# A change to a kernel

A Trainium2 kernel in raw Bass. Each change is traced through the code before it is run; then its result is given, and at the end why.

## The inputs

From the reference program:

~~~python
D_MODEL = 1024
BATCH = 1
SEQ = 512
DEPTH = 2
DEC_BATCH = 8
DEC_SEQ = 8
PAST_LEN = 1024
PAGE_SIZE = 128
N_A = DEPTH // 2
N_B = DEPTH - N_A
A_HEADS = 8
A_DK = 128
A_DV = 128
A_QK = A_HEADS * A_DK
A_VD = A_HEADS * A_DV
QKV_W = 2 * A_QK + A_VD
A_IN = QKV_W + A_VD + 2 * A_HEADS
A_CONV = 4
A_CHUNK = 64
B_HEADS = 8
B_DH = 64
B_VD = 2 * B_DH
B_QD = 2 * B_HEADS * B_DH
B_KVD = B_QD + B_HEADS * B_VD
ROPE_THETA = 10000.0
Q_BLOCK = 128
D_FF = 2816
F_CONV = 3
EPS = 1e-6
kernel_name = 'yoco_gdn_diffattn_convffn_step'
_drawn_inputs = setup_inputs
def setup_inputs(seed: int = 0) -> dict:
    key = jax.random.key(seed)
    ks = iter(jax.random.split(key, 40))
    f32 = jnp.float32
    def nrm(shape, scale):
        return jax.random.normal(next(ks), shape, f32) * scale
    def gain(shape):
        return 1.0 + nrm(shape, 0.02)
    n_pages = PAST_LEN // PAGE_SIZE
    n_used = DEC_BATCH * n_pages
    n_pool = n_used + max(n_used // 4, 1)
    page_table = jax.random.permutation(next(ks), n_pool)[:n_used].reshape(
        DEC_BATCH, n_pages).astype(jnp.int32)
    A = jax.random.uniform(next(ks), (N_A, A_HEADS), f32, 1.0, 16.0)
    dt = jnp.exp(jax.random.uniform(next(ks), (N_A, A_HEADS), f32, math.log(1e-3), math.log(1e-1)))
    return {
        'x_prompt': nrm((BATCH, SEQ, D_MODEL), 1.0),
        'x_sample': nrm((DEC_BATCH, DEC_SEQ, D_MODEL), 1.0),
        'state_delta': nrm((N_A, DEC_BATCH, A_HEADS, A_DK, A_DV), 0.1),
        'state_dconv': nrm((N_A, DEC_BATCH, A_CONV - 1, QKV_W), 1.0),
        'state_fconv': nrm((DEPTH, DEC_BATCH, F_CONV - 1, D_FF), 1.0),
        'cache_k': nrm((n_pool, PAGE_SIZE, 2 * B_HEADS, B_DH), 1.0),
        'cache_v': nrm((n_pool, PAGE_SIZE, B_HEADS, B_VD), 1.0),
        'page_table': page_table,
        'a_norm': gain((N_A, D_MODEL)),
        'a_w_in': nrm((N_A, D_MODEL, A_IN), D_MODEL ** -0.5),
        'a_conv_w': nrm((N_A, A_CONV, QKV_W), A_CONV ** -0.5),
        'a_A_log': jnp.log(A),
        'a_dt_bias': dt + jnp.log(-jnp.expm1(-dt)),
        'a_o_gain': gain((N_A, A_DV)),
        'a_w_out': nrm((N_A, A_VD, D_MODEL), A_VD ** -0.5),
        'kv_norm': gain((D_MODEL,)),
        'w_kv': nrm((D_MODEL, B_KVD), D_MODEL ** -0.5),
        'b_norm': gain((N_B, D_MODEL)),
        'b_w_q': nrm((N_B, D_MODEL, B_QD), D_MODEL ** -0.5),
        'b_lambda': nrm((N_B, 4, B_DH), 0.1),
        'b_subln': gain((N_B, B_VD)),
        'b_w_out': nrm((N_B, B_HEADS * B_VD, D_MODEL), (B_HEADS * B_VD) ** -0.5),
        'f_norm': gain((DEPTH, D_MODEL)),
        'f_w_up': nrm((DEPTH, D_MODEL, 2 * D_FF), D_MODEL ** -0.5),
        'f_conv_w': nrm((DEPTH, F_CONV, D_FF), F_CONV ** -0.5),
        'f_w_down': nrm((DEPTH, D_FF, D_MODEL), D_FF ** -0.5),
        'final_norm': gain((D_MODEL,)),
    }
def setup_inputs(seed=0):
    import zlib
    import numpy as np
    out = dict(_drawn_inputs(seed))
    spreads = {}
    factors = {'a_o_gain': 3.75, 'kv_norm': 2.85, 'b_norm': 5.566, 'b_subln': 6.295, 'final_norm': 2.79}
    for name, (base, spread) in spreads.items():
        noise = np.random.default_rng([zlib.crc32(name.encode()), seed]).standard_normal(out[name].shape)
        drawn = base * np.exp(spread * noise) if base else spread * noise
        out[name] = __import__('jax').numpy.asarray(drawn.astype(out[name].dtype))
    for name, factor in factors.items():
        out[name] = (out[name] * factor).astype(out[name].dtype)
    return out
~~~

## The kernel

This version passes the check below. Parts that the changes do not touch are left out, as marked.

~~~python
from contextlib import ExitStack
import concourse.bass as bass
from concourse import mybir
F32 = mybir.dt.float32
FR = mybir.dt.float32r
I32 = mybir.dt.int32
BF = mybir.dt.bfloat16
ALU = mybir.AluOpType
ACT = mybir.ActivationFunctionType
AX = mybir.AxisListType
P = 128
D = 1024
KB = D // P
SEQ = 512
NS = 8
TS = 8
ST = NS * TS
T = SEQ + ST
HALF = T // 2
TD = T + ST
NT = SEQ // P
# ... lines 22 to 32 left out
KRING = 4
EPS = 1e-6
LAM_INIT = 0.8 - 0.6 * 0.7408182206817179
SA = CA - 1 + TS
SF = CF - 1 + TS
LA = SEQ + CA - 1 + NS * SA
LF = SEQ + CF - 1 + NS * SF
RA = NS * (CA - 1) + CA
RF = NS * (CF - 1) + CF
TA = (NS + 1) * (CA - 1)
# ... lines 43 to 49 stand in the diff
C_CAUSAL = 1424
C_NEW = 1552
C_COS = 2064
C_SIN = 2384
C_MAP = 2704
C_END = 2706
O_BASE = 16512
O_HT = 0
O_ACC = O_HT + KB * T
O_SQ = O_ACC + T
O_RB = O_SQ + T
O_C = O_RB + T
O_SM = O_C + 2720
O_S = O_SM + 1100
O_NT = O_S + H * P
# ... lines 65 to 67 left out
def yoco_step(nc, io):
# ... lines 69 to 75 left out
    with ctx:
# ... lines 77 to 86 left out
        PS = ctx.enter_context(nc.psum_tensor("PS", [P, 8, 512], F32))
# ... lines 88 to 100 left out
        def at(off, *shape):
            n = size(shape)
            return shaped(place(off, n, F32), shape)
# ... lines 104 to 115 left out
        acc, sq, rb = at(O_ACC, T), at(O_SQ, T), at(O_RB, T)
        C = at(O_C, C_END)
        ident, ones = C[:, C_ID:C_ID + P], C[:, C_ONE:C_ONE + P]
        S = at(O_S, H, P)
# ... lines 120 to 188 left out
        X = at(oq, NT + 1, D)
# ... lines 190 to 201 left out
        gB = at(O_NT, 16, 512)
        gA = at(O_NT + 16 * 512, 16, 512)
# ... lines 204 to 209 left out
        junk = [at(O_RB, 512), at(o + 6 * KB * P, 512)]
# ... lines 211 to 225 left out
        QT = at(o, H, T); OT = at(o, H, T); ol = at_r(o, H, T)
# ... lines 227 to 247 left out
        hsq, hrb, sqs = at(O_SQ, SEQ), at(O_RB, SEQ), at(O_NT, H, ST)
# ... lines 249 to 283 left out
        gpe = [sem("gpe0"), sem("gpe1")]
        gdv = [sem("gdv0"), sem("gdv1")]
        gac = [sem("gac0"), sem("gac1")]
# ... lines 287 to 311 left out
        def one_of(i, n=1):
            return slice(i * n, (i + 1) * n) if isinstance(i, int) else bass.ds(i * n, n)
# ... lines 314 to 317 left out
        def bc(v, n):
            return v.unsqueeze(2).to_broadcast([v.shape[0], v.shape[1], n])
        def bu(v, n):
            return v.unsqueeze(1).to_broadcast([v.shape[0], n, v.shape[1]])
        def u4(v):
            return v.rearrange("p (u c) -> p u c", u=4)
        class Chain:
            def __init__(self, eng, s):
                self.eng, self.s, self.n, self.off = eng, s, 0, 0
            def link(self, ins):
                self.n += 1
                ins.then_inc(self.s, 1)
                self.eng.wait_ge(self.s, self.off + self.n)
            def enter(self, off):
                self.off, self.at = off, self.n
# ... lines 333 to 340 stand in the diff
            return sum(1 for x in rounds if x <= r)
        def turns(groups):
            if len(groups) == 1:
                return [(r, groups[0]) for r in range(1, ROUNDS + 1)]
            first, second = groups
            order = [(1, first), (1, second), (2, first)]
            for r in range(3, ROUNDS + 1):
# ... lines 348 to 355 stand in the diff
        def only(kind, u, i):
            return qkvT[:, H + 4 * kind + i, u * P:(u + 1) * P]
# ... lines 358 to 363 stand in the diff
            for s, n in ((cm_evac, 2), (siluA, 2), (tailA_done, 2), (up_act, 2), (up_tail, 2), (act_lo, 2), (dn_ev, 4), (d_o, 1),
                         (psc, 4), (pex, 4), (pam, 4), (pat, 4), (pae, 4), (ppv, 4), (poe, 4)):
                sp.sem_inc(s, n)
            with nc.allow_non_contiguous_dma(reason="small rows"):
                sp.dma_start(C[:, 0:C_PROMPT], consts[:, 0:C_PROMPT]).then_inc(ld_c, 16)
                sp.dma_start(X[:, 0:NT, :], x_prompt[0].rearrange("(t p) d -> p t d", p=P)).then_inc(ld_x, 16)
                sp.dma_start(X[0:ST, NT, :], x_sample.rearrange("s t d -> (s t) d")).then_inc(ld_x, 16)
                w_in = a_w_in[0].rearrange("(k p) n -> p k n", p=P)
                for n in range(2):
                    sp.dma_start(inW.raw[n], w_in[:, :, n * P:(n + 1) * P]).then_inc(ld_in[n], 16)
                sp.dma_start(C[:, C_PROMPT:C_END], consts[:, C_PROMPT:C_END]).then_inc(ld_pt, 16)
                sp.dma_start(alog, a_A_log[0:1].to_broadcast([P, H])).then_inc(ld_pt, 16)
                sp.dma_start(dtb, a_dt_bias[0:1].to_broadcast([P, H])).then_inc(ld_pt, 16)
                sp.dma_start(lamv.rearrange("p a b -> p (a b)"),
                             b_lambda.rearrange("n a b -> n (a b)").to_broadcast([P, 256])).then_inc(ld_pt, 16)
# ... lines 379 to 382 left out
            def stream(w, slots, sems, iters, done, base, started=False):
                if not started:
                    first_two(w, slots, sems)
                with sp.Fori(1, iters) as i:
# ... lines 387 to 401 left out
            sp.wait_ge(gdv[1], NT * len(R_DVE))
            sp.wait_ge(gac[1], NT * len(R_ACT))
# ... lines 404 to 429 left out
            def ffn(l):
# ... lines 431 to 443 left out
                for p in range(3):
                    b0, nb = FB[p], NB[p]
                    with sp.Fori(0 if p else 1, nb // 2) as i:
# ... lines 447 to 452 left out
                    with sp.Fori(0, 2) as i:
# ... lines 454 to 461 left out
            def conv_tails(l, src, c0, c1):
                sp.dma_start(p_fconv[l, 0][:, c0:c1], src[0:CF - 1, 0:c1 - c0]).then_inc(out_rows, 16)
                sp.dma_start(s_fconv[l].rearrange("s r c -> (s r) c")[:, c0:c1], src[CF - 1:TF, 0:c1 - c0]).then_inc(out_rows, 16)
# ... lines 465 to 467 left out
            def out_kv(n):
                c = n % 2
                for t in range(NT + 1):
                    rows = P if t < NT else ST
                    m = 5 * c + t
                    if n < 2:
                        sp.wait_ge(rope_done, m + 1)
                        src, s = tok[m % 2][0:rows, :], out_k[m % 2]
                        kd, sd = p_k, s_k
                    else:
                        sp.wait_ge(v_done, m + 1)
                        src, s = (Vp[:, t, c * 512:(c + 1) * 512] if t < NT else Vn[0:ST, c * 512:(c + 1) * 512]), out_s
                        kd, sd = p_v, s_v
                    dst = (kd[0].rearrange("t h d -> t (h d)")[t * P:(t + 1) * P, c * 512:(c + 1) * 512] if t < NT
                           else sd.rearrange("s t h d -> (s t) (h d)")[:, c * 512:(c + 1) * 512])
                    sp.dma_start(dst, src).then_inc(s, 16)
# ... lines 484 to 502 left out
            def k_page(s, j, dyn):
                page(cache_k, Kr[:, j % KRING], ld_kp[j], bass.ds(NPG * s + j, 1) if dyn else slice(NPG * s + j, NPG * s + j + 1),
                     k_tr if dyn or s or j >= KRING else None, 2 * NPG * s + (2 * (j - KRING) + 2))
            def v_page(s, j):
                page(cache_v, Vr[:, j], ld_vp[j], slice(NPG * s + j, NPG * s + j + 1))
# ... lines 508 to 521 left out
            with sp.Fori(1, NS - 1) as p:
# ... lines 523 to 530 left out
            sp.dma_start(gfin, final_norm.unsqueeze(0).to_broadcast([P, D])).then_inc(ld_pt, 16)
            ffn(1)
            for t in range(NT + 1):
# ... lines 534 to 538 left out
                dst = y_prompt[0, t * P:(t + 1) * P, :] if t < NT else y_sample.rearrange("s t d -> (s t) d")
                sp.dma_start(dst, ytok[t][0:rows, :]).then_inc(out_y[t % 2], 16)
# ... lines 541 to 547 left out
        def _(pe):
            def mm(out, lhsT, rhs, start=True, stop=True):
                return nc.tensor.matmul(out, lhsT, rhs, start=start, stop=stop)
            def tr(out, in_, n=P):
                return nc.tensor.transpose(out, in_, ident[0:n, 0:n])
# ... lines 553 to 558 left out
            for m in range(KB):
# ... lines 560 to 562 left out
                for t in range(NT):
                    tr(PS[:, b, t * P:(t + 1) * P], X[:, t, m * P:(m + 1) * P])
                tr(PS[:, b + 1, 0:ST], X[0:ST, NT, m * P:(m + 1) * P], ST).then_inc(xt_done, 1)
# ... lines 566 to 586 left out
            def channels3(n2, w, wbase, h, l, base, heads=False, first=0, sums=False):
                with pe.Fori(first, n2) as i:
                    for n in range(2):
                        pe.wait_ge(w_lo, 2 * i + (wbase + n + 1))
                        pe.wait_ge(cm_evac, base + 2 * i + (n + 1))
                        for f in range(2):
                            c = slice(f * HALF, (f + 1) * HALF)
# ... lines 594 to 611 left out
            def up(l, p):
                with pe.Fori(0, NB[p] // 2) as i:
                    for j in range(2):
# ... lines 615 to 617 left out
                        for v in range(2):
# ... lines 619 to 622 left out
                            for h in range(2):
                                c = slice(h * HALF, (h + 1) * HALF)
# ... lines 625 to 630 left out
            def down(l, p):
                nb = NB[p]
                def partial(n, ks):
                    for h in range(2):
                        c = slice(h * HALF, (h + 1) * HALF)
# ... lines 636 to 639 left out
                with pe.Fori(0, 2) as i:
# ... lines 641 to 692 left out
            def turn_out(c, g, src, bank):
                pe.wait_ge(f_sc, 2 * c + g + 1)
                for u in range(4):
                    last = tr(PS[:, bank, u * P:(u + 1) * P], src[:, u, :])
# ... lines 697 to 707 left out
            def delta(groups, it, sample, done=None):
                def before(g, r):
                    for s, rounds in ((gdv[g], R_DVE), (gac[g], R_ACT)):
                        if r in rounds:
                            pe.wait_ge(s, len(rounds) * it + upto(rounds, r))
                for r, g in turns(groups):
                    G = gA if g == 0 else gB
                    b = [4 * g + n for n in range(4)]
                    if r == 1:
                        pe.wait_ge(stgA[g], 2 * it + 2)
                        pe.wait_ge(stgP[g], 2 * it + 2)
                        if done is not None:
                            pe.wait_ge(gdv[g], len(R_DVE) * it)
                    else:
                        before(g, r - 1)
                    def sl(s, u):
                        return G[:, s, u * P:(u + 1) * P]
                    def bk(n, u):
                        return PS[:, b[n], u * P:(u + 1) * P]
                    if r == 1:
                        mm(PS[:, b[1], :], ones, G[:, GX, :])
                        for u in range(4):
                            tr(bk(2, u), sl(KS, u))
                        for u in range(4):
                            last = tr(bk(3, u), sl(VS, u))
                    elif r == 2:
                        for u in range(4):
                            last = tr(bk(0, u), sl(KH, u))
                    elif r == 3:
                        for u in range(4):
                            mm(bk(1, u), sl(QS, u), sl(KHT, u))
                        for u in range(4):
                            last = mm(bk(2, u), sl(KHT, u), sl(KHT, u))
                    elif r == 4:
                        for u in range(4):
# ... lines 743 to 768 stand in the diff
                        for u in range(4):
                            mm(bk(2, u), sl(RR, u), sl(PT, u))
                        for u in range(4):
                            last = tr(bk(3, u), sl(PT, u))
                    elif r == 10:
                        for u in range(4):
                            mm(bk(0, u), sl(NTT, u), sl(NN, u))
                        for u in range(4):
                            last = mm(bk(1, u), sl(NN, u), sl(NTT, u))
                    elif r == 11:
                        for u in range(4):
                            mm(bk(2, u), sl(N2, u), sl(YY, u))
                        for u in range(4):
                            last = mm(bk(3, u), sl(N2T, u), sl(N2, u))
                    elif r == 12:
                        for u in range(4):
                            last = mm(bk(0, u), sl(N4, u), sl(YY, u))
                    elif r == 13:
                        for u in range(4):
                            last = mm(bk(1, u), sl(DI, u), sl(YY, u))
                    elif r == 14 and not sample:
                        if done is not None:
                            pe.wait_ge(f_z, 2 * done + g + 1)
                        for u in range(4):
                            mm(bk(2, u), sl(KHT, u), S[:, 4 * g + u, :])
                        for u in range(4):
                            last = mm(bk(3, u), sl(QS, u), S[:, 4 * g + u, :])
                    elif r == 14:
                        pe.wait_ge(ld_ss, 16 * 8)
                        pe.wait_ge(s_only, 1)
                        for u in range(4):
                            for kind in range(2):
                                for i in range(4):
                                    for j in range(4):
                                        c = slice(32 * j, 32 * j + 32)
                                        last = mm(PS[c, 2 + kind, u * P:(u + 1) * P], only(kind, u, i)[:, c],
                                                  SS[:, u, 4 * j + i, :], i == 0, i == 3)
                    elif r == 15:
                        for u in range(4):
                            last = mm(bk(0, u), sl(TT, u), sl(ZZ, u))
                    elif r == 16:
                        for u in range(4):
                            last = mm(bk(1, u), sl(ATT, u), sl(VN, u))
                        if not sample:
                            for u in range(4):
                                last = mm(bk(2, u), sl(KD, u), sl(VN, u))
                    last.then_inc(gpe[g], 1)
                    if g == groups[-1]:
                        if r == 12 and done is not None:
                            for gg in range(2):
                                if sample:
                                    turn_out(done, gg, raw_out(done, gg), 4 + gg)
                                else:
                                    turn_out(done, gg, u4((gB if gg else gA)[:, KS, :]), 4 * gg + 3)
                        if sample and r <= 13:
                            if r == 1:
                                pe.wait_ge(xl_ready, X_Z + 6)
                            out_piece(r - 1)
                            if r == 13:
                                out_piece(13)
                        elif sample and r < 16:
# ... lines 830 to 837 stand in the diff
            delta((0,), NT, True, NT - 1)
            def state(n):
                u, c = n // 2, 2 * (n % 2)
                pe.wait_ge(s_vexp, u + 1)
                if n == 1:
                    pe.wait_ge(cm_evac, M_WO[0] + 2)
                if n >= 2:
                    pe.wait_ge(s_upd, n - 1)
                for a in range(c, c + 2):
                    r = slice(32 * a, 32 * a + 32)
                    last = mm(PS[:, 4 + a, :], gA[r, KD, u * P:(u + 1) * P],
# ... lines 849 to 853 left out
            pe.wait_ge(gdv[0], (NT + 1) * len(R_DVE))
            turn_out(NT, 0, u4(gA[:, OO, :]), 3)
# ... lines 856 to 896 left out
            def kv_steps(n, h, t, ks):
                c = slice(t * P, (t + 1) * P)
# ... lines 899 to 947 left out
            def prompt_scores(p, qt):
# ... lines 949 to 957 left out
                for m in range(2):
                    r = slice(64 * m, 64 * m + 64)
# ... lines 960 to 1050 left out
            def first_tile(n, f, ks):
                c = slice(f * HALF, (f + 1) * HALF)
# ... lines 1053 to 1106 left out
        def _(dve):
# ... lines 1108 to 1110 left out
            def copy(out, in_):
                return V.tensor_copy(out, in_)
            def tt(out, a, b, op):
                return V.tensor_tensor(out, a, b, op)
# ... lines 1115 to 1153 left out
            link(tt(sp1, sp1, bu(dtb, NT + 1), ALU.add))
            V.scalar_tensor_tensor(sp2, sp1, -1.0, sp1, ALU.mult, ALU.max).then_inc(ab_x, 1)
            dve.wait_ge(ab_exp, 1)
            link(V.tensor_scalar(beta, beta, 1.0, None, ALU.add))
            link(V.reciprocal(beta, beta))
            link(V.tensor_scalar(sp1, sp1, 0.0, None, ALU.max))
            link(tt(sp1, sp1, sp2, ALU.add))
            link(V.scalar_tensor_tensor(gate, sp1, -1.0, bu(alog, NT + 1), ALU.mult, ALU.mult))
            for hh in range(2):
                r = slice(64 * hh, 64 * hh + 64)
# ... lines 1164 to 1171 left out
            link(V.tensor_reduce(seq4, C[:, C_SEQ16:C_SEQ16 + 16].rearrange("p (j i) -> p i j", j=4), AX.X, ALU.add))
            link(tt(lamt, lamv[:, 0::2, :], lamv[:, 1::2, :], ALU.mult))
            V.tensor_reduce(lams, lamt, AX.X, ALU.add).then_inc(lam_v, 1)
            dve.wait_ge(lam_e, 1)
            link(V.scalar_tensor_tensor(nlam, lame[:, 1:2], -LAM_INIT, lame[:, 0:1], ALU.add, ALU.subtract))
            V.scalar_tensor_tensor(rowc, C[:, C_MAP + 1:C_MAP + 2], nlam, C[:, C_MAP:C_MAP + 1], ALU.mult,
                                   ALU.add).then_inc(lam_ok, 1)
# ... lines 1179 to 1186 left out
            with dve.Fori(0, NQ // 2) as i:
                ch.enter(10 * i)
                for n in range(2):
# ... lines 1190 to 1202 left out
                    for a in range(1, CA):
                        ins = V.scalar_tensor_tensor(cv[:, 0:m], pad[:, a:a + m], tp[:, w + a:w + a + 1],
                                                     cv[:, 0:m], ALU.mult, ALU.add)
# ... lines 1206 to 1215 left out
            with dve.Fori(0, 4) as i:
# ... lines 1217 to 1235 left out
            def out_gated(c, g):
                dve.wait_ge(f_tr, 2 * c + g + 1)
                z = zT[:, 4 * g:4 * g + 4, tokens(c)]
                V.scalar_tensor_tensor(z, u4(PS[:, 4 + g if isinstance(c, int) else 4 * g + 3, :]),
# ... lines 1240 to 1245 left out
            def out_early(m):
                dve.wait_ge(cm_done, M_WO[0] - KB + m + 1)
                tt(hT[:, m, 0:SPLIT], PS[:, 6 + m % 2, 0:SPLIT], hT[:, m, 0:SPLIT], ALU.add).then_inc(cm_evac, 1)
# ... lines 1249 to 1251 left out
            def delta(groups, it, sample, done=None):
                def behind(r):
# ... lines 1254 to 1261 left out
                    if sample and r == 5:
                        dve.wait_ge(stgA[0], 2 * it + 2)
                        dve.wait_ge(gac[0], len(R_ACT) * it + upto(R_ACT, 2))
                        dve.wait_ge(gpl[0], len(R_POOL) * it + upto(R_POOL, 2))
                        for kind, slot in enumerate((KHT, QS)):
                            for i in range(4):
                                c = slice(TS * i, TS * i + TS)
                                last = copy(qkvT[:, H + 4 * kind + i, 0:SEQ].rearrange("p (x n) -> p x n", n=32)[:, :, c],
                                            gA[:, slot, :].rearrange("p (x n) -> p x n", n=32)[:, :, c])
                        last.then_inc(s_only, 1)
                    if sample and r == 14:
                        decay(0)
                        out_early(6)
                def turn(r, g):
                    if r not in R_DVE:
# ... lines 1277 to 1282 stand in the diff
                    def G4(s):
                        return u4(G[:, s, :])
                    def act(r_):
                        dve.wait_ge(gac[g], len(R_ACT) * it + upto(R_ACT, r_))
                    def pool(r_):
                        dve.wait_ge(gpl[g], len(R_POOL) * it + upto(R_POOL, r_))
                    if r == 1:
                        link(copy(gs_all[g], scal[:, :, bass.ds(8 * it + 4 * g, 4)] if not isinstance(it, int) else
                                  scal[:, :, 8 * it + 4 * g:8 * it + 4 * g + 4]))
                    elif r == 3:
                        act(1)
                        link(tt(G4(DA), G4(DD), bc(rqs, P), ALU.mult))
                        link(tt(G4(DA), G4(DA), bu(M[1], 4), ALU.mult))
                    dve.wait_ge(gpe[g], ROUNDS * it + r)
                    out = gdv[g]
                    if r == 1:
                        for u in range(4):
                            ins = V.tensor_scalar(G[:, DD, u * P:(u + 1) * P], b[1][:, u * P:(u + 1) * P],
                                                  gc[:, u:u + 1], 0.0, ALU.subtract, ALU.max)
                        ins.then_inc(stgD[g], 1)
                        ins = tt(G4(KH), u4(b[2]), bc(rk, P), ALU.mult)
                    elif r == 3:
                        pool(1)
                        link(tt(G[:, AM_, :], b[1], G[:, DA, :], ALU.mult))
# ... lines 1307 to 1319 stand in the diff
                        ins = V.scalar_tensor_tensor(G4(YY), u4(b[2]), -1.0, bu(ident, 4), ALU.mult, ALU.add)
                    elif r == 10:
                        ins = copy(G[:, N2T, :], b[1])
                    elif r == 11:
                        dve.wait_ge(gdv[g], len(R_DVE) * it + upto(R_DVE, 9))
                        ins = tt(G[:, YY, :], b[2], G[:, YY, :], ALU.add)
                    elif r == 12:
                        dve.wait_ge(gdv[g], len(R_DVE) * it + upto(R_DVE, 11))
                        ins = tt(G[:, YY, :], b[0], G[:, YY, :], ALU.add)
                    elif r == 14:
                        pool(2)
                        link(tt(G4(ZZ), u4(b[2]), bc(nbe, P), ALU.mult))
                        link(tt(G4(TQ), u4(b[3]), bc(rqe, P), ALU.mult))
                        ins = tt(G[:, ZZ, :], G[:, ZZ, :], G[:, VS, :], ALU.add)
                    elif r == 16:
                        if sample:
                            ins = tt(G[:, OO, :], b[1], G[:, TQ, :], ALU.add)
                        else:
                            tt(raw_out(it, g), u4(b[1]), G4(TQ), ALU.add)
                            pool(14)
                            Sg = S[:, 4 * g:4 * g + 4, :].rearrange("p a n -> p (a n)")
                            ins = tt(Sg, Sg, b[2], ALU.add)
                    ins.then_inc(out, 1)
                for r, g in turns(groups):
                    turn(r, g)
# ... lines 1345 to 1350 stand in the diff
                delta((0, 1), i, False, i + (-1))
                ch.leave(DELTA_LINKS, NT - 1)
            delta((0,), NT, True, NT - 1)
            def state(n):
                dve.wait_ge(s_decay, n // 2 + 1)
                dve.wait_ge(s_upd_mm, n + 1)
                v = SS[:, n // 2, NS * (n % 2):NS * (n % 2) + NS, :].rearrange("p (c a) n -> p c (a n)", c=2)
                c = 4 + 2 * (n % 2)
                tt(v, v, PS[:, c:c + 2, :], ALU.add).then_inc(s_upd, 1)
# ... lines 1360 to 1366 left out
            for a in range(2):
                za = z[:, :, a, :]
                src = PS[:, 3, :].rearrange("p (u a n) -> p u a n", u=4, a=2)[:, :, a, :]
                ins = V.scalar_tensor_tensor(za, src, hgT[:, 0:1], za, ALU.mult, ALU.mult)
# ... lines 1371 to 1379 left out
            def residual(base, xbase=None, n=None, done=None):
                for m in range(KB):
                    if done is None:
                        dve.wait_ge(cm_done, base + m + 1)
                        banks = 2 * (m % 2)
                    else:
                        dve.wait_ge(ft_done, done + m + 1)
                        banks = 2 * (m % 4)
                    tt(two(hT[:, m, :]), halves(banks), two(hT[:, m, :]), ALU.add).then_inc(cm_evac, 1)
# ... lines 1389 to 1394 left out
            for m in range(KB + 3):
                if m < KB:
                    dve.wait_ge(cm_done, M_WO[0] + m + 1)
                    tt(hT[:, m, SPLIT:T], PS[:, m % 4, 0:T - SPLIT], hT[:, m, SPLIT:T], ALU.add).then_inc(cm_evac, 1)
# ... lines 1399 to 1403 left out
            def gated(l, p, w, m):
                with dve.Fori(0, NB[p] // 2) as i:
                    ch.enter(8 * i)
                    for n in range(2):
# ... lines 1408 to 1418 left out
                        for a in range(1, CF):
                            ins = V.scalar_tensor_tensor(cv[:, 0:m], pad[:, a:a + m], tp[:, w + a:w + a + 1],
                                                         cv[:, 0:m], ALU.mult, ALU.add)
# ... lines 1422 to 1440 left out
            def ffn(l):
# ... lines 1442 to 1449 left out
                for p in range(3):
                    gated(l, p, w, m)
                    base = FT * l + TB[p] + 2 * NB[p]
                    if p < 2:
                        for c in range(KB):
                            dve.wait_ge(ft_done, base + c + 1)
                            tt(two(hT[:, c, :]), halves(2 * (c % 4)), two(hT[:, c, :]), ALU.add).then_inc(dn_ev, 1)
# ... lines 1457 to 1465 left out
            def rope(r, m, t, c):
                rows = P if t < NT else ST
                ps = PS[0:rows, t, :].rearrange("p (h d) -> p h d", d=64)
                cs = bu(cosr[0:rows, t, :], 8)
                s1 = bu(sinr[0:rows, t, 0:32], 8)
                s2 = bu(sinr[0:rows, t, 32:64], 8)
# ... lines 1472 to 1484 left out
                tt(tok[r % 2][0:rows, :], ra[0:rows, :], rbb[0:rows, :], ALU.add).then_inc(rope_done, 1)
# ... lines 1486 to 1499 left out
            def p_max(p, qt):
                dve.wait_ge(psc, 4 * p + (qt + 5))
                V.tensor_reduce(nmx[:, qt, :], PS[:, 0:2, 0:(qt + 1) * P], AX.X, ALU.max, negate=True).then_inc(pmx, 1)
            def p_mix(p, qt):
# ... lines 1504 to 1509 left out
                V.scalar_tensor_tensor(Am[qt % 2][:, 0:n], Pm[qt % 2][:, 1, 0:n], cmix[:, qt:qt + 1],
                                       Am[qt % 2][:, 0:n], ALU.mult, ALU.add).then_inc(pam, 1)
# ... lines 1512 to 1519 left out
            def d_max(s):
                dve.wait_ge(d_sc, s + 1)
                V.tensor_reduce(dnm, d_scores, AX.X, ALU.max, negate=True).then_inc(d_mx, 1)
# ... lines 1523 to 1564 left out
            rows = ident.rearrange("p (j r m t) -> p j r m t", j=4, r=2, m=2)
            for r in range(2):
                link(tt(sel[:, 32 * r:32 * r + 32].rearrange("p (j t) -> p j t", j=4), rows[:, :, r, 0, :],
                        rows[:, :, r, 1, :], ALU.add))
# ... lines 1569 to 1602 left out
        def _(act):
# ... lines 1604 to 1608 left out
            def copy(out, in_):
                return A.activation(out, in_, ACT.Copy)
# ... lines 1611 to 1635 left out
            with nc.allow_non_contiguous_dma(reason="small rows"):
                for r, v in enumerate((a_norm[0:1], f_norm[0:1], kv_norm.unsqueeze(0), b_norm[0:1], f_norm[1:2],
                                       final_norm.unsqueeze(0))):
# ... lines 1639 to 1676 left out
            with act.Fori(0, H) as i:
# ... lines 1678 to 1684 left out
            with act.Fori(H, NQ // 2) as i:
# ... lines 1686 to 1701 left out
            def out_sums(c, raws):
                for g, _ in raws:
                    act.wait_ge(gdv[g], len(R_DVE) * c + len(R_DVE))
                copy(tock, eps)
                for g, src in raws:
                    for u in range(4):
                        last = f(junk[g][:, u * P:(u + 1) * P], src[:, u, :], ACT.Square, accum_out=ssq[:, 4 * g + u:4 * g + u + 1])
# ... lines 1709 to 1713 left out
            def out_scaled(g, src, dst):
                for u in range(4):
                    last = f(dst[:, u, :], src[:, u, :], ACT.Copy, scale=ssq[:, 4 * g + u:4 * g + u + 1])
# ... lines 1717 to 1724 left out
            def delta(groups, it, sample, done=None):
                for g in groups:
                    G = gA if g == 0 else gB
                    act.wait_ge(gfree[g], it + 1)
                    for hq, slots in ((0, ((QS, ACT.Copy),)), (2 * H, ((VS, ACT.Copy),))):
                        for s, fn in slots:
                            if sample:
                                src = qkvT[:, hq:hq + 8, SEQ:T]
                                dst = G[:, s, :].rearrange("p (h n) -> p h n", h=H)
                            else:
                                src = qkvT[:, hq + 4 * g:hq + 4 * g + 4, bass.ds(it * P, P)]
                                dst = u4(G[:, s, :])
                            f(dst, src, fn).then_inc(stgA[g], 1)
                def behind(r):
                    if done is not None:
                        if r == 2:
                            out_sums(done, [(gg, raw_out(done, gg)) for gg in range(2)])
                        if r == 7:
                            out_factors()
                            if not sample:
                                for gg in range(2):
                                    act.wait_ge(gpl[gg], len(R_POOL) * it + upto(R_POOL, 2))
                                copy(tock, eps)
                            for gg in range(2):
                                if sample:
                                    out_scaled(gg, raw_out(done, gg), raw_out(done, gg))
                                else:
                                    out_scaled(gg, raw_out(done, gg), u4((gB if gg else gA)[:, KS, :]))
# ... lines 1753 to 1755 left out
                            for gg in range(2):
                                out_high(done, gg)
                        if sample and 3 <= r <= 11 and r % 2:
                            early_weights(2 + (r - 3) // 2)
                    if r == 9 and not sample and done is None:
                        early_weights(0)
                        early_weights(1)
                def turn(r, g):
                    if r not in R_ACT:
# ... lines 1765 to 1770 stand in the diff
                        act.wait_ge(stgD[g], it + 1)
                        ins = f(G[:, DD, :], G[:, DD, :], ACT.Exp, scale=-1.0)
                    elif r == 2:
# ... lines 1774 to 1786 stand in the diff
                        ins = copy(G[:, N2, :], b[0])
                    elif r == 11:
                        ins = copy(G[:, N4, :], b[3])
                    elif r == 13:
                        ins = copy(G[:, TT, :], b[1])
                    elif r == 15:
                        ins = copy(G[:, VN, :], b[0])
                    ins.then_inc(gac[g], 1)
                    if sample and r == 13:
                        early_weights(7)
# ... lines 1797 to 1801 left out
            delta((0, 1), 0, False)
            with act.Fori(1, NT) as i:
                ch.enter(DELTA_ACT * i + (-DELTA_ACT))
                delta((0, 1), i, False, i + (-1))
                ch.leave(DELTA_ACT, NT - 1)
            act.wait_ge(s_dec, 1)
            link(f(egS.rearrange("p a b -> p (a b)"), PS[:, 7, 0:64], ACT.Exp))
            delta((0,), NT, True, NT - 1)
            out_sums(NT, [(0, u4(gA[:, OO, :]))])
            out_factors()
            out_scaled(0, u4(gA[:, OO, :]), u4(gA[:, OO, :]))
# ... lines 1813 to 1827 left out
            def ffn(l):
# ... lines 1829 to 1835 left out
                for p in range(3):
                    with act.Fori(0, NB[p] // 2) as i:
# ... lines 1838 to 1863 left out
            def turned(r):
                t, c = r % 5, (r // 5) % 2
                dst = KTp if r < 10 else QT
                act.wait_ge(kt_tr, r + 1)
                src = PS[:, 5 + r % 2, :].rearrange("p (q n) -> p q n", q=4)
                if t < NT:
                    f(dst[:, 4 * c:4 * c + 4, t * P:(t + 1) * P], src, ACT.Copy, scale=1.0 if r < 10 else 0.125
                      ).then_inc(kt_ev, 1)
                elif r < 10:
                    copy(KTn[:, 4 * c:4 * c + 4, :], src[:, :, 0:ST]).then_inc(kt_ev, 1)
                else:
                    f(QT[:, 4 * c:4 * c + 4, SEQ:T], src[:, :, 0:ST], ACT.Copy, scale=0.125).then_inc(kt_ev, 1)
            half(1)
            norm(2, 0, False, 7)
            for n in range(6):
# ... lines 1879 to 1883 left out
                if n in (2, 3):
                    for t in range(NT + 1):
                        rows = P if t < NT else ST
                        act.wait_ge(kv_mm, 5 * n + t + 1)
                        c = slice((n - 2) * 512, (n - 1) * 512)
                        dst = Vp[:, t, c] if t < NT else Vn[0:ST, c]
                        A.activation(dst, PS[0:rows, t, :], ACT.Copy, scale=rt[0:rows, t:t + 1]).then_inc(v_done, 1)
# ... lines 1891 to 1926 left out
            def head_log(m, src, dst):
# ... lines 1928 to 1930 left out
                f(dst, src, ACT.Ln, bias=eps, scale=1.0 / P).then_inc(hn_ln, 1)
# ... lines 1932 to 1991 left out
        def _(pool):
# ... lines 1993 to 1995 left out
            def copy(out, in_):
                return G_.tensor_copy(out, in_)
# ... lines 1998 to 2004 left out
            def square_sum(m, evac, cols):
                pool.wait_ge(cm_evac, evac)
                link(mul(sq[:, cols], hT[:, m, cols], hT[:, m, cols]))
                link(G_.tensor_tensor(acc[:, cols], acc[:, cols], sq[:, cols], ALU.add))
            def out_product(l, w):
                for m in range(KB):
# ... lines 2011 to 2016 left out
                    link(G_.tensor_tensor(acc, acc, sq, ALU.add))
# ... lines 2018 to 2020 left out
            for m in range(KB):
# ... lines 2022 to 2024 left out
                G_.tensor_tensor(acc, acc, sqb[m], ALU.add).then_inc(sq_used, 1)
                pool.wait_ge(sq_used, m + 1)
            pool.sem_inc(acc_ready, 1)
            with pool.Fori(0, NQ // 2) as i:
                ch.enter(2 * i)
                for n in range(2):
# ... lines 2031 to 2034 left out
                    dst = tailA[:, bass.ds(2 * i + n, 1), :].rearrange("p a b -> p (a b)")
                    copy(dst[:, 0:CA - 1], padA[n][:, SEQ:SEQ + CA - 1])
                    copy(dst[:, CA - 1:TA].rearrange("p (s x) -> p s x", s=NS),
# ... lines 2038 to 2042 left out
            def delta(groups, it, sample):
                cp = C_SAMPLE if sample else C_PROMPT
                M = [C[:, cp + P * n:cp + P * (n + 1)] for n in range(4)]
                for g in groups:
                    G = gA if g == 0 else gB
                    gt = gateS if sample else gst[g]
                    pool.wait_ge(gfree[g], it + 1)
# ... lines 2050 to 2053 left out
                    for s, hq in ((KS, H),):
                        if sample:
                            src = qkvT[:, hq:hq + 8, SEQ:T]
                            dst = G[:, s, :].rearrange("p (h n) -> p h n", h=H)
                        else:
                            src = qkvT[:, hq + 4 * g:hq + 4 * g + 4, bass.ds(it * P, P)]
                            dst = u4(G[:, s, :])
                        copy(dst, src).then_inc(stgP[g], 1)
                    mul(u4(G[:, GX, :]), bu(M[0], 4), bc(gt, P)).then_inc(stgP[g], 1)
                for r in R_POOL:
                    for g in groups:
                        G = gA if g == 0 else gB
                        ge = gs[g][1]
                        bt = betaS if sample else bst[g]
                        def G4(s):
                            return u4(G[:, s, :])
                        if r == 1:
                            pool.wait_ge(gac[g], len(R_ACT) * it + 1)
                            link(mul(G4(DE), G4(DD), bc(bt, P)))
                            link(mul(G4(DR), G4(DE), bu(M[3], 4)))
                            ins = mul(G4(DE), G4(DE), bu(M[2], 4))
                        elif r == 2:
                            mul(G4(VS), G4(VS), bc(bt, P))
                            pool.wait_ge(gdv[g], len(R_DVE) * it + 1)
                            ins = mul(G4(KD), G4(KH), bc(ge[:, 4:8], P))
                        elif r == 14:
                            if sample:
                                continue
                            pool.wait_ge(gdv[g], len(R_DVE) * it + upto(R_DVE, 14))
# ... lines 2083 to 2085 left out
                    if r == 2 and not sample:
                        for g in groups:
                            pool.wait_ge(stgP[g], 2 * it + 2)
                        take_wait()
                        mul(tack, eps, eps)
                        copy(qkvT[:, H:2 * H, tokens(it)], zero.unsqueeze(2).to_broadcast([P, H, P]))
                    if r == 2 and isinstance(it, int) and it == 0:
                        for n in range(2):
                            low(woutA, n, W_WO[0] + n)
                for g in groups if not sample else ():
                    pool.wait_ge(gdv[g], len(R_DVE) * it + upto(R_DVE, R_FREE))
# ... lines 2097 to 2105 left out
            delta((0, 1), 0, False)
            with pool.Fori(1, NT) as i:
                ch.enter(DELTA_POOL * i + (-DELTA_POOL))
                gtile = gate[:, bass.ds(i, 1), :].rearrange("p a h -> p (a h)")
                btile = beta[:, bass.ds(i, 1), :].rearrange("p a h -> p (a h)")
                delta((0, 1), i, False)
                ch.leave(DELTA_POOL, NT - 1)
            seq16 = C[:, C_SEQ16:C_SEQ16 + 16]
            mul(gx16, bc(gateS, 16), bu(seq16, 4)).then_inc(s_gx, 1)
            delta((0,), NT, True)
            link(G_.memset(acc, 0.0))
            for m in range(2, KB):
                low(woutA, m % 2, W_WO[0] + m)
                square_sum(m - 2, M_WO[0] - KB + m + 1, slice(0, SPLIT))
            pool.wait_ge(gac[0], (NT + 1) * len(R_ACT))
            for u in range(4):
                v = gA[:, VN, u * P:(u + 1) * P]
                mul(vexp[:, u], bu(v, 4), bc(seq4, P)).then_inc(s_vexp, 1)
            for m in range(KB - 2, KB):
                square_sum(m, M_WO[0] - KB + m + 3, slice(0, SPLIT))
            for m in range(KB):
                square_sum(m, B_WO[0] + m + 3, slice(SPLIT, T))
# ... lines 2128 to 2130 left out
            def ffn(l):
# ... lines 2132 to 2137 left out
                for p in range(3):
                    with pool.Fori(0, NB[p] // 2) as i:
                        ch.enter(2 * i)
                        for n in range(2):
# ... lines 2142 to 2145 left out
                            dst = tailF[:, bass.ds(2 * i + (FB[p] + n), 1), :].rearrange("p a b -> p (a b)")
                            copy(dst[:, 0:CF - 1], padF[n][:, SEQ:SEQ + CF - 1])
                            copy(dst[:, CF - 1:TF].rearrange("p (s x) -> p s x", s=NS),
# ... lines 2149 to 2158 left out
                    for m in range(KB):
                        if p < 2 or m < 4:
                            refill(m // 4, m % 4, TB[p] + 2 * NB[p])
                        if p == 2:
# ... lines 2163 to 2165 left out
                            square_sum(m, B_DN[l] + 3 + m, slice(0, T))
                pool.sem_inc(acc_ready, 1)
            ffn(0)
            for n in range(1, 12):
# ... lines 2170 to 2172 left out
                if n == 4:
                    pool.wait_ge(rb_ready, 3)
                    copy(ident_b, ident).then_inc(b_masks, 1)
# ... lines 2176 to 2181 left out
            def place(s):
                for m in range(2):
                    r = slice(64 * m, 64 * m + 64)
                    src = QT[r, :, SEQ + TS * s:SEQ + TS * (s + 1)]
                    for v in range(2):
                        dst = QD[r, v, 0:P].rearrange("p (j x) -> p j x", j=4)[:, :, 8 * m:8 * m + 8]
# ... lines 2188 to 2263 left out
~~~

## The check

Each version is built for the chip and then run in the instruction-level simulator with its race detector on. The run must end, and the outputs must be finite and agree with the reference within bounds. A version can fail by a data race, a semaphore race, a deadlock, NaN or inf, wrong values, a read of memory that it has not written, or a refusal by the build. The simulator fills memory that was never written with NaN and refuses most reads of bytes that still belong to an earlier tile. The race detector takes semaphore waits and drains, with what follows from them, as order. Queue order serves between TensorE's matmuls and transposes, except in the row-tile case below; on another engine it does not order a compute instruction's write after an earlier compute instruction's read, whatever the distance. It also counts as data races, when nothing orders them, two engines on one PSUM bank and 32-partition quadrant, reads included; two matmuls from different row tiles of one tiling mode into one bank and quadrant; and two Pool instructions in which different Q7 cores both read or both write the same 16 partitions, the cores being counted from each operand's start partition. A wait on an engine's compute instruction covers its earlier compute instructions. Most reads of SBUF or PSUM bytes last written under another tensor's name are refused, padding included.

## Change 1, to the kernel above

~~~diff
--- before.py
+++ after.py
@@ -43,7 +43,7 @@
 TF = (NS + 1) * (CF - 1)
 FB, NB, FT = (0, 8, 16), (8, 8, 6), 2 * NF + 3 * KB
 TB = (0, 24, 48)
-DELTA_LINKS, DELTA_ACT, DELTA_POOL = 20, 7, 9
+DELTA_LINKS, DELTA_ACT, DELTA_POOL = 18, 5, 9
 C_ID, C_ONE, C_PROMPT, C_SAMPLE = 0, 128, 256, 768
 C_SAME = 1280
 C_SEQ16 = 1408
@@ -333,8 +333,8 @@
             def leave(self, per, count):
                 assert self.n - self.at == per, (self.n - self.at, per)
                 self.n, self.off = self.at + per * count, 0
-        R_DVE = [1, 3, 4, 5, 6, 7, 8, 9, 10, 11, 12, 14, 16]
-        R_ACT = [1, 2, 4, 5, 6, 7, 9, 10, 11, 13, 15]
+        R_DVE = [1, 3, 4, 5, 7, 8, 9, 10, 11, 12, 14, 16]
+        R_ACT = [1, 2, 4, 6, 8, 9, 10, 11, 13, 15]
         R_POOL = [1, 2, 14]
         ROUNDS = 16
         def upto(rounds, r):
@@ -348,8 +348,8 @@
                 order += [(r, first), (r - 1, second)]
             return order + [(ROUNDS, second)]
         (QS, KS, VS, DD, DA, DE, DR, KD, KHT, EE, RR, ATT, ET, PT, E2, E2T) = range(16)
-        KH, AM_, E4, E4T, E8, NN, NTT, DI, YY, N2, N2T, N4, TT, ZZ, TQ, VN, OO = (
-            KS, E2T, DD, DA, DE, DR, EE, ET, E2, E2T, DD, DA, DE, RR, ET, DR, EE)
+        KH, AM_, PK, NN, NTT, DI, YY, N2, N2T, N4, TT, ZZ, TQ, VN, OO = (
+            KS, E2T, E2, DR, EE, ET, E2, E2T, DD, DA, DE, RR, ET, DR, EE)
         GX = E2T
         def tokens(c):
             return slice(c * P, (c + 1) * P) if isinstance(c, int) else bass.ds(P * c, P)
@@ -358,6 +358,11 @@
         def raw_out(c, g):
             return qkvT[:, 4 * g:4 * g + 4, tokens(c)]
         R_FREE = 14
+        X_ET, X_E, X_PT = (slice(32 * n, 32 * n + 32) for n in range(3))
+        def part(n):
+            return slice(32 * n, 32 * n + 32)
+        def pack(G):
+            return G[:, PK, 0:4 * 96].rearrange("p (b n) -> p b n", b=4)
         block = ctx.enter_context(nc.Block())
         @block.sync
         def _(sp):
@@ -743,26 +748,23 @@
                             tr(bk(0, u), sl(AM_, u))
                         for u in range(4):
                             last = tr(bk(1, u), sl(EE, u))
-                    elif r == 5:
-                        for u in range(4):
-                            mm(bk(2, u), sl(ET, u), sl(EE, u))
-                        for u in range(4):
-                            last = mm(bk(3, u), sl(EE, u), sl(ET, u))
-                    elif r == 6:
-                        for u in range(4):
-                            mm(bk(0, u), sl(E2, u), sl(PT, u))
-                        for u in range(4):
-                            mm(bk(1, u), sl(E2T, u), sl(E2, u))
-                        for u in range(4):
-                            last = mm(bk(2, u), sl(E2, u), sl(E2T, u))
-                    elif r == 7:
-                        for u in range(4):
-                            mm(bk(0, u), sl(E4, u), sl(PT, u))
-                        for u in range(4):
-                            last = mm(bk(1, u), sl(E4T, u), sl(E4, u))
-                    elif r == 8:
-                        for u in range(4):
-                            last = mm(bk(0, u), sl(E8, u), sl(PT, u))
+                    elif r in (5, 6, 7, 8):
+                        K = pack(G)
+                        for m in range(4):
+                            for n in range(4):
+                                one_ = ident[part(m), part(m)]
+                                if r == 5:
+                                    c = slice(n * P + 32 * m, n * P + 32 * m + 32)
+                                    e, et, pt = G[part(m), EE, c], G[part(m), ET, c], one_
+                                else:
+                                    e, et, pt = (K[part(m), n, x] for x in (X_E, X_ET, X_PT))
+                                out = PS[part(n), b[m], :]
+                                if r < 8:
+                                    mm(out[:, X_E], et, e)
+                                if r < 7:
+                                    mm(out[:, X_ET], e, et)
+                                mm(out[:, X_PT], one_, pt, True, False)
+                                last = mm(out[:, X_PT], e, pt, False, True)
                     elif r == 9:
                         for u in range(4):
                             mm(bk(1, u), sl(PT, u), sl(RR, u))
@@ -830,8 +832,8 @@
                             out_piece(r)
             pe.wait_ge(gates, 1)
             delta((0, 1), 0, False)
-            with pe.Fori(1, NT) as i:
-                delta((0, 1), i, False, i + (-1))
+            for i in range(1, NT):
+                delta((0, 1), i, False, i - 1)
             pe.wait_ge(s_gx, 1)
             pe.wait_ge(gdv[1], NT * len(R_DVE))
             mm(PS[:, 7, 0:64], ones, gx16.rearrange("p a b -> p (a b)")).then_inc(s_dec, 1)
@@ -1277,6 +1279,7 @@
                         return
                     G = gA if g == 0 else gB
                     b = [PS[:, 4 * g + n, :] for n in range(4)]
+                    banks = PS[:, 4 * g:4 * g + 4, :]
                     (gc, ge, rk, nbe, rqs, rqe) = gs[g]
                     cp = C_SAMPLE if sample else C_PROMPT
                     M = [C[:, cp + P * n:cp + P * (n + 1)] for n in range(4)]
@@ -1307,13 +1310,14 @@
                         link(tt(G[:, EE, :], b[2], G[:, DE, :], ALU.mult))
                         ins = tt(G[:, RR, :], b[2], G[:, DR, :], ALU.mult)
                     elif r == 4:
-                        link(copy(G[:, ET, :], b[1]))
-                        ins = tt(G4(PT), u4(b[1]), bu(ident, 4), ALU.add)
+                        ins = copy(G[:, ET, :], b[1])
                     elif r == 5:
-                        ins = copy(G[:, E2, :], b[2])
-                    elif r in (6, 7, 8):
-                        dve.wait_ge(gdv[g], len(R_DVE) * it + upto(R_DVE, r - 1))
-                        ins = tt(G[:, PT, :], b[0], G[:, PT, :], ALU.add)
+                        ins = copy(pack(G), banks[:, :, 0:96])
+                    elif r == 7:
+                        ins = copy(pack(G)[:, :, 32:96], banks[:, :, 32:96])
+                    elif r == 8:
+                        for n in range(2):
+                            ins = copy(u4(G[part(n), PT, :])[:, :, part(n)], banks[part(n), :, X_PT])
                     elif r == 9:
                         link(copy(G[:, NN, :], b[1]))
                         link(copy(G[:, NTT, :], b[2]))
@@ -1345,6 +1349,8 @@
                     if g == groups[-1] and done is not None:
                         behind(r)
             dve.wait_ge(z_act, 8)
+            V.memset(gA[:, PT, :], 0.0)
+            V.memset(gB[:, PT, :], 0.0)
             delta((0, 1), 0, False)
             with dve.Fori(1, NT) as i:
                 ch.enter(DELTA_LINKS * i + (-DELTA_LINKS))
@@ -1765,6 +1771,7 @@
                         return
                     G = gA if g == 0 else gB
                     b = [PS[:, 4 * g + n, :] for n in range(4)]
+                    banks = PS[:, 4 * g:4 * g + 4, :]
                     act.wait_ge(gpe[g], ROUNDS * it + r)
                     if r == 1:
                         link(copy(G[:, VS, :], b[3]))
@@ -1774,13 +1781,11 @@
                         ins = copy(G[:, KHT, :], b[0])
                     elif r == 4:
                         ins = copy(G[:, ATT, :], b[0])
-                    elif r == 5:
-                        ins = copy(G[:, E2T, :], b[3])
                     elif r == 6:
-                        link(copy(G[:, E4, :], b[1]))
-                        ins = copy(G[:, E4T, :], b[2])
-                    elif r == 7:
-                        ins = copy(G[:, E8, :], b[1])
+                        ins = copy(pack(G), banks[:, :, 0:96])
+                    elif r == 8:
+                        for n in range(2, 4):
+                            ins = copy(u4(G[part(n), PT, :])[:, :, part(n)], banks[part(n), :, X_PT])
                     elif r == 9:
                         ins = copy(G[:, DI, :], b[3])
                     elif r == 10:
~~~

### Trace

1. Hunks in order.
- `DELTA_LINKS` 20→18, `DELTA_ACT` 7→5.
- `R_DVE` loses 6; `R_ACT` loses 5 and 7 and gains 8 (semaphores `gdv`, `gac`).
- Slot aliases: `PK` = E2 = slot 14, the same slot as `YY`.
- New `X_ET` 0:32, `X_E` 32:64, `X_PT` 64:96, `part(n)`, `pack(G)` of shape [128, 4, 96].
- PE rounds 5–8: 32×32 matmuls, operands at partitions `part(m)`, output `PS[part(n), b[m], :]`.
- PE `Fori(1, NT)` unrolled in Python.
- DVE: `banks`; rounds 4, 5, 7, 8 rewritten.
- DVE: memsets of `gA[:, PT]` and `gB[:, PT]` (slot 13).
- ACT: `banks`; rounds 6, 8 rewritten.

2. Link counts. DVE round 4 loses one `link` per group, so 20−2 = 18. ACT round 6 loses one per group, so 7−2 = 5. No added line links. Both `assert`s in `leave` hold.

3. Round counts. `len(R_DVE)` = 12, `len(R_ACT)` = 10, and every printed wait uses `len` and `upto`. For `it` = 0, PE round 6 waits `gdv` ≥ upto(5) = 4, round 7 waits `gac` ≥ 4, round 8 waits `gdv` ≥ 5, round 9 waits `gdv` ≥ 6 and `gac` ≥ 5. For `it` = 2, round 9 waits 30 and 25; for the sample, `it` = 4, it waits 54 and 45. Each evacuating round ends in one `then_inc`. The unrolled PE loop passes integers into the same expressions. No count is short.

4. Row tiles and banks. The row tile is m and the bank is `b[m]`, so within one group's round no two row tiles share a bank. Group 0 has banks 0–3, group 1 banks 4–7. Across rounds: the full-size transposes of round 4 (banks 0, 1) precede round 5 through `before(g, 4)`, which waits on both evacuations. Bank 2 (round 3) was read by DVE round 3, which PE round 4 waited for. Round 9 follows both round 8 evacuations. The output quadrant `part(n)` starts at 0/32/64/96, as the printed round 14 sample matmuls `PS[c, 2 + kind, ...]` do with a 128-row operand; the Trainium skill, "TensorE: Matmul & The Clock Gate", allows tile positions at 0/32/64/96 and measures 4×4 packing. It also warns of a fault in XBUS quadrant 3, which concerns `xbus_sel`, a field these lines do not set.

5. Written bits. Per bank and quadrant the order is X_E (start), X_ET (start), X_PT `True, False`, X_PT `False, True`. The last start clears the region and sets columns 64:96; the next matmul adds there, with no start in between. All four columns ranges that DVE round 5 reads (0:96) are written for all m, n. Round 7 writes 32:96 and the copy reads 32:96; round 8 writes and reads 64:96.

6. Mathematics. Operand (m, n) in round 5 is diagonal block m of unit n; the result lands at partitions n, bank m. After `pack`, `K[part(m), n]` holds unit m, block n. The placement swaps each round: after rounds 5, 6, 7, 8 partition means unit, block, unit, block. Round 8 leaves partition n = block n, bank m = unit m, which matches `u4(G[part(n), PT, :])[:, :, part(n)]`. Values: round 5 gives X_E = ETᵀ·E = E², X_ET = (E²)ᵀ, X_PT = I + Eᵀ. Round 6 gives E⁴ and PT + (E²)ᵀPT; round 7 E⁸; round 8 PT + (E⁸)ᵀPT. This equals the old product, provided EE is block-diagonal in 32-blocks, or finer blocks. The content of mask `M[2]` is left out; E¹⁶ = 0 in the old series points to blocks of at most 16, and the correction N, N², N⁴ to 8 blocks.

7. One bank, two engines? Round 8: DVE reads quadrants 0, 1 and ACT quadrants 2, 3 of the same banks. The check counts bank and quadrant, so these are apart. Round 9: DVE reads b[1], b[2], ACT b[3]. DVE round 9 waits `gpe` round 9, which followed ACT round 8.

8. Other users of banks now touched. Rounds 5–8 now write b[3] through round 8. For prompt trips `turn_out(..., 4*gg + 3)` writes banks 3 and 7 at the second group's round 12; it is read by `out_gated`, whose call site in `behind` is left out. The next writes to b[3] are round 14 and round 1, unchanged, so rounds 5–8 come later than before only in the next trip. In the sample pass `out_piece` uses banks 6–7 per `out_early`, and group 0 stays in 0–3. No overlap appears.

9. Slot 14 hazards. DVE round 5 writes PK. The earlier reader of slot 14 is PE round 13 of the previous trip (`YY`), covered by the wait on `gpe`. ACT round 6 overwrites PK after PE round 6 read it (`gpe` wait), and after DVE round 5's write through PE's wait on `gdv`. DVE round 7 likewise follows ACT round 6 through PE round 7. DVE round 9 writes `YY` after PE round 8 read `K`. Slots DD, DA, DE lose users only. Removed wait: `gdv` self-wait for the in-place PT add, which is gone with it.

10. PT copies in round 8. Earlier reader: PE round 9 of the previous trip, covered by `gpe`. The two DVE copies write disjoint partitions; only the last increments, and a wait on it covers the earlier. Off-diagonal entries come from the memsets; no alias maps to slot 13 (`TQ`, `DI` = ET, slot 12). Does ACT round 8's write follow the memset? ACT waits PE round 8, which waited `gdv`, incremented by DVE instructions later than the memset. DVE round 8 waits the same chain. PE round 9 reads the zeros after `gdv` ≥ 6. Closed.

11. The memsets against earlier users of the bytes. `gB` = `at(O_NT, 16, 512)`, slot 13 at O_NT+6656; `gA` slot 13 at O_NT+14848. These words overlay the earlier phase's buffers. The only adjacent order is `dve.wait_ge(z_act, 8)`. Other first writers wait `gfree[g] ≥ it + 1`; DVE's first old write to G came after `gpe` round 1, which follows `stgA`, hence `gfree`. The memsets precede that chain. The layout of the earlier phase (lines 120–209) and the increments of `gfree` and `z_act` are left out, so which readers occupy those bytes cannot be shown. `z_act` ≥ 8 marks ACT's last z projection, which follows PE's last matmul of that projection, and that covers PE's earlier reads of weight and activation buffers.

12. Weighing. Counts, banks, written bits, slot reuse and the product all close on printed lines. The riskiest new access is the pair of memsets placed ahead of the `gfree` chain; the line that orders them is `dve.wait_ge(z_act, 8)`. A race there is possible but not shown. A build refusal of a (96, 96) tile and a mask wider than 32 are lesser risks. The forecast is a pass.

Verdict before the run: it passes the check (chance of passing: 62 in 100).

### Result

The version passed the check. It also gave the right result on a Trainium2 chip.

## Why change 1 passed

A near version failed with a data race:

~~~text
PsumBankConflict: PSUM bank conflict (core 0): DVE READ(PS) and the earlier Activation READ(PS) both use PSUM bank 0, partitions 0-31, and nothing orders them: the earlier instruction is Activation instruction #190 and engine DVE is only synchronized with Activation instructions through #189.
Prior Instruction I-14405 : ACT Activation wait:S[gpe0]>=5 out=[dt.float32@f19372_8192_129_set+7172:[[8196, 128], [128, 4], [1, 64]]] in=[dt.float32@PS_set:[[4096, 128], [512, 4], [1, 64]], 0, 1, 0] func=ActivationFunctionType.Copy  update:S[gac0]++1
[cut]
~~~

From that version to this one (the hunks that bear on the fault; 2 others are left out):

~~~diff
--- before.py
+++ after.py
@@ -334,6 +334,6 @@
                 assert self.n - self.at == per, (self.n - self.at, per)
                 self.n, self.off = self.at + per * count, 0
-        R_DVE = [1, 3, 4, 5, 6, 7, 8, 9, 10, 11, 12, 14, 16]
-        R_ACT = [1, 2, 4, 5, 6, 8, 9, 10, 11, 13, 15]
+        R_DVE = [1, 3, 4, 5, 7, 8, 9, 10, 11, 12, 14, 16]
+        R_ACT = [1, 2, 4, 6, 8, 9, 10, 11, 13, 15]
         R_POOL = [1, 2, 14]
         ROUNDS = 16
@@ -751,24 +749,21 @@
                         for u in range(4):
                             last = tr(bk(1, u), sl(EE, u))
-                    elif r == 5:
-                        for i in range(4):
-                            for u in range(4):
-                                c = slice(u * P + 32 * i, u * P + 32 * i + 32)
-                                e, et = G[part(i), EE, c], G[part(i), ET, c]
-                                out = PS[part(u), b[i], :]
-                                mm(out[:, P_E], et, e)
-                                mm(out[:, P_ET], e, et)
-                                last = mm(out[:, P_PT], e, ident[part(i), part(i)])
-                    elif r < 9 and r > 5:
+                    elif r in (5, 6, 7, 8):
                         K = pack(G)
                         for m in range(4):
                             for n in range(4):
-                                k = K[part(m), n, :]
+                                one_ = ident[part(m), part(m)]
+                                if r == 5:
+                                    c = slice(n * P + 32 * m, n * P + 32 * m + 32)
+                                    e, et, pt = G[part(m), EE, c], G[part(m), ET, c], one_
+                                else:
+                                    e, et, pt = (K[part(m), n, x] for x in (X_E, X_ET, X_PT))
                                 out = PS[part(n), b[m], :]
                                 if r < 8:
-                                    mm(out[:, P_E], k[:, K_ET], k[:, K_E])
-                                if r == 6:
-                                    mm(out[:, P_ET], k[:, K_E], k[:, K_ET])
-                                last = mm(out[:, P_PT], k[:, K_IE], k[:, K_PT])
+                                    mm(out[:, X_E], et, e)
+                                if r < 7:
+                                    mm(out[:, X_ET], e, et)
+                                mm(out[:, X_PT], one_, pt, True, False)
+                                last = mm(out[:, X_PT], e, pt, False, True)
                     elif r == 9:
                         for u in range(4):
@@ -1318,13 +1313,10 @@
                         ins = copy(G[:, ET, :], b[1])
                     elif r == 5:
-                        src = banks[:, :, 32:96].rearrange("p b (a n) -> p b a n", a=2)
-                        dst = pack(G)[:, :, 64:128].rearrange("p b (a n) -> p b a n", a=2)
-                        ins = tt(dst, src, idz[:, 0, :].unsqueeze(1).unsqueeze(1).to_broadcast([P, 4, 2, 32]), ALU.add)
-                    elif r in (6, 7):
-                        ins = tt(pack(G)[:, :, 64:128], banks[:, :, 32:96],
-                                 bu(idz.rearrange("p a n -> p (a n)"), 4), ALU.add)
+                        ins = copy(pack(G), banks[:, :, 0:96])
+                    elif r == 7:
+                        ins = copy(pack(G)[:, :, 32:96], banks[:, :, 32:96])
                     elif r == 8:
                         for n in range(2):
-                            ins = copy(u4(G[part(n), PT, :])[:, :, part(n)], banks[part(n), :, P_PT])
+                            ins = copy(u4(G[part(n), PT, :])[:, :, part(n)], banks[part(n), :, X_PT])
                     elif r == 9:
                         link(copy(G[:, NN, :], b[1]))
@@ -1792,9 +1782,9 @@
                     elif r == 4:
                         ins = copy(G[:, ATT, :], b[0])
-                    elif r in (5, 6):
-                        ins = copy(pack(G)[:, :, 0:64], banks[:, :, 0:64])
+                    elif r == 6:
+                        ins = copy(pack(G), banks[:, :, 0:96])
                     elif r == 8:
                         for n in range(2, 4):
-                            ins = copy(u4(G[part(n), PT, :])[:, :, part(n)], banks[part(n), :, P_PT])
+                            ins = copy(u4(G[part(n), PT, :])[:, :, part(n)], banks[part(n), :, X_PT])
                     elif r == 9:
                         ins = copy(G[:, DI, :], b[3])
~~~

The change holds where it could most easily break, at the evacuation of the packed rounds. Each round spreads its 32×32 results over all four `banks` of a group and all four quadrants, so a 128-partition read touches every bank and quadrant. The check's rule, also stated in the Trainium skill, "PSUM — Partial Sum Buffer", is that two engines must not access one bank and quadrant unordered, even when both only read.

Rounds 5, 6 and 7 each have one reader: `R_DVE` has 5 and 7, `R_ACT` has 6. PE's `before(g, r - 1)` and the `gpe` waits order each round after the last. Round 8 has two readers, split by quadrant: `range(2)` on DVE, `range(2, 4)` on ACT.

The near version lists 5 and 6 in both `R_DVE` and `R_ACT`. I-14405 waits `S[gpe0]>=5` and reads `[512, 4], [1, 64]` on 128 partitions, which is ACT's round 5 `banks[:, :, 0:64]`. The DVE instruction is cut from the message, but the diff fixes it: round 5's read of `banks[:, :, 32:96]` is released by the same `gpe` value with no wait on `gac` for round 5, while DVE's round 6 read follows ACT's round 5 through PE's `before(g, 5)`. This version needs no such DVE add: `mm(out[:, X_PT], one_, pt, True, False)` moves the identity term onto PE. The near version on a chip: not run.

The trace in hindsight. Steps 3, 5 and 7 decided it, though step 7 tested only rounds 8 and 9 and left the single reader of rounds 5–7 unstated.

Step 5 is false in "All four columns ranges": 0:96 holds three, `X_ET`, `X_E`, `X_PT`. Step 3 overstates in "every printed wait uses `len` and `upto`": Pool waits on `len(R_ACT) * it + 1` and `len(R_DVE) * it + 1`, which still hold because round 1 is first in both lists.

Steps 6, 8 and 11 rested on left-out lines. The result settles the memset order, the (96, 96) tile and the width of `M[2]` for these inputs.

To carry over. When small matmuls are packed so that one round's results cover every bank and quadrant of a group, list the engines that evacuate each round. Two engines released by the same PE semaphore, when nothing else orders one after the other, must be split by bank or 32-partition quadrant; different columns do not separate them.
